# A change to a kernel

A Trainium2 kernel in raw Bass. Each change is traced through the code before it is run; then its result is given, and at the end why.

## The inputs

From the reference program:

~~~python
D_MODEL = 1024
BATCH = 1
SEQ = 256
DEPTH = 1
DIFF_HEADS = D_MODEL // 256
DIFF_QK_DIM = 64
DIFF_V_DIM = 2 * DIFF_QK_DIM
DIFF_WIDTH = DIFF_HEADS * DIFF_V_DIM
MOBA_HEADS = D_MODEL // 128
MOBA_HEAD_DIM = 64
MOBA_WIDTH = MOBA_HEADS * MOBA_HEAD_DIM
MOBA_BLOCK = 256
MOBA_TOPK = 3
MIX_WIDTH = DIFF_WIDTH + MOBA_WIDTH
Q_BLOCK = 128
DIFF_QK_COLS = DIFF_HEADS * 2 * DIFF_QK_DIM
IN_COLS = 2 * DIFF_QK_COLS + DIFF_WIDTH + 3 * MOBA_WIDTH
REL_BUCKETS = 32
REL_MAX_DIST = 128
N_BIAS_COLS = 2 * DIFF_HEADS + MOBA_HEADS
PEER_HEADS = 8
PEER_NKEYS = 128
PEER_N_EXPERTS = PEER_NKEYS * PEER_NKEYS
PEER_KEY_DIM = 128
PEER_TOPK = 16
PEER_CHUNK = 128
NORM_EPS = 1e-6
NEG_INF = -1e30
kernel_name = 'hymba_diffattn_moba_peer_block'
_drawn_inputs = setup_inputs
def setup_inputs(seed: int = 0) -> dict:
    key = jax.random.key(seed)
    ks = jax.random.split(key, 18)
    D = D_MODEL
    f32 = jnp.float32
    nrm = lambda k, shape, s: jax.random.normal(k, shape, f32) * s
    return {
        'x': nrm(ks[0], (BATCH, SEQ, D), 1.0),
        'c': nrm(ks[1], (BATCH, D), 1.0),
        'rel_bias': nrm(ks[2], (REL_BUCKETS, N_BIAS_COLS), 0.5),
        'w_ada': nrm(ks[3], (DEPTH, D, 6 * D), D ** -0.5),
        'b_ada': nrm(ks[4], (DEPTH, 6 * D), 0.02),
        'norm1_g': 1.0 + nrm(ks[5], (DEPTH, D), 0.05),
        'w_in': nrm(ks[6], (DEPTH, D, IN_COLS), D ** -0.5),
        'diff_lambda': nrm(ks[7], (DEPTH, 4, DIFF_QK_DIM), 0.1),
        'diff_subln_g': 1.0 + nrm(ks[8], (DEPTH, DIFF_V_DIM), 0.05),
        'w_out': nrm(ks[9], (DEPTH, MIX_WIDTH, D), MIX_WIDTH ** -0.5),
        'norm2_g': 1.0 + nrm(ks[10], (DEPTH, D), 0.05),
        'peer_wq': nrm(ks[11], (DEPTH, D, PEER_HEADS * 2 * PEER_KEY_DIM), D ** -0.5),
        'peer_keys': nrm(ks[12], (DEPTH, PEER_HEADS, 2, PEER_NKEYS, PEER_KEY_DIM), PEER_KEY_DIM ** -0.5),
        'peer_u': nrm(ks[13], (DEPTH, PEER_N_EXPERTS, D), D ** -0.5),
        'peer_v': nrm(ks[14], (DEPTH, PEER_N_EXPERTS, D), PEER_HEADS ** -0.5),
        'final_g': 1.0 + nrm(ks[15], (D,), 0.05),
    }
def setup_inputs(seed=0):
    import zlib
    import numpy as np
    out = dict(_drawn_inputs(seed))
    spreads = {}
    factors = {}
    for name, (base, spread) in spreads.items():
        noise = np.random.default_rng([zlib.crc32(name.encode()), seed]).standard_normal(out[name].shape)
        drawn = base * np.exp(spread * noise) if base else spread * noise
        out[name] = __import__('jax').numpy.asarray(drawn.astype(out[name].dtype))
    for name, factor in factors.items():
        out[name] = (out[name] * factor).astype(out[name].dtype)
    return out
~~~

## The kernel

This version passes the check below. Parts that the changes do not touch are left out, as marked.

~~~python
from contextlib import ExitStack
import concourse.bass as bass
from concourse import mybir
P = 128
D = 1024
SEQ = 256
DC = D // P
TT = SEQ // P
DIFF_HEADS = 4
MOBA_HEADS = 8
DH = 64
GW = 256
# ... lines 13 to 21 left out
BLOCKS = 128
STREAM = 2 * BLOCKS
RAW = 5
HI = 3
WS = 3
WHOLE = 6
HALVED = (7, 8)
SPLIT = {"win0": 3, "win1a": 6}
LATE = 11
LAST = 4
EXP_AT = 38
POOL_LOW = 46
# ... lines 34 to 39 stand in the diff
NG = SEQ // GT
GP = 2
GATE_SCALE = 2.0 ** 14
EPS = 1e-6
MASKED = -1e30
LAMBDA_INIT = 0.8 - 0.6
QK_SCALE = DH ** -0.5
TABLE = P - 1 + SEQ
LOG_BUCKETS = [16, 19, 21, 24, 27, 31, 35, 40, 46, 52, 59, 67, 77, 87, 99, 113]
PIECE = DC * D
ALU = mybir.AluOpType
ACT = mybir.ActivationFunctionType
# ... lines 52 to 60 left out
def hybrid_peer_layer(nc, x, c_col, c_row, rel_t, w_mod, w_gate, cols, b_row, lam, final_g,
                      w_in, w_out, wq, keys_t, u_t, v_b, out):
    base = (nc.sbuf_base + 31) // 32 * 32
    with ExitStack() as ctx:
        ctx.enter_context(nc.sbuf_tensor("arena", [P, 52900], F32))
        def at(name, word, shape, dt=F32):
            return nc.alloc_sbuf_tensor_at(name, shape, dt, offset=base + 4 * word)
        def sem(name):
            return ctx.enter_context(nc.semaphore(name))
        R = [0, PIECE, 2 * PIECE, 3 * PIECE, 4 * PIECE]
        RAW0, X0, M0, G20, S0 = 40960, 45056, 47104, 51200, 52224
        act = at("act", 0, [P, BLOCKS, SEQ])
# ... lines 73 to 79 left out
        place = {"win0": R[4], "win1a": R[1] + 4096, "win1b": R[0], "win2": R[2], "wo": R[4], "wq0": R[2], "wq1": R[0]}
        wide_of = {n: D // 2 if n in ("win1a", "win1b") else D for n in place}
        full = {n: at(n, w, [P, DC, wide_of[n]]) for n, w in place.items()}
        low_of = {n: at(n + "_low", place[n], [P, DC, wide_of[n]], F32R) for n in ("win0", "win1a", "win1b", "win2", "wo", "wq0", "wq1")}
        first_high = {"win0": [at(f"win0_high{n}", R[3] + 1024 + 2048 * n, [P, D], F32R) for n in range(2)],
                      "win1a": [at(f"win1a_high{n}", R[3] + 6144 + 512 * n, [P, D // 2], F32R) for n in range(2)]}
        step_high = [at(f"step_high{n}", w, [P, DC, GW], F32R) for n, w in enumerate((R[3] + 4096, R[4]))]
        high_of = [at(f"high{n}", w, [P, DC, GW], F32R) for n, w in enumerate((R[3], R[3] + 2048, M0))]
        hh = at("hh", R[1], [P, 2, DC, SEQ], F32R)
        logit = at("logit", R[1] + 4096, [P, 2, 2, SEQ])
        prob = at("prob", R[1] + 5120, [P, 2, 2, SEQ])
        probT = at("probT", R[1] + 6144, [P, 2, 4, P])
        g1b = at("g1b", R[1] + 7168, [P, D])
        qk = at("qk", R[3], [P, 2 * PAIRS, SEQ])
# ... lines 94 to 98 left out
        qT = at("qT", R[3] + 4096, [P, LISTS, SEQ])
# ... lines 100 to 114 left out
        end_split = at("end_split", 9216, [P, 2, SEQ], F32R)
        peer = at("peer", 4096, [P, TT, D])
        hi_t = at("hi", R[4], [P, HI, D], F32R)
        h2r = at("h2r", R[4] + 4096, [P, 2, DC, SEQ], F32R)
        corr = at("corr", R[4] + 2048, [P, 2, 2, SEQ])
# ... lines 120 to 129 left out
        hT = at("hT", RAW0 + 2048, [P, DC, SEQ])
        xs = at("xs", X0, [P, TT, D])
        bias = at("bias", M0, [P, MAPS, SEQ])
        diff_out = at("diff_out", M0, [P, TT, 512])
        head_junk = at("head_junk", M0 + 1024, [P, TT * DIFF_HEADS, P])
        keys = at("keys", M0 + 2048, [P, LISTS, KEYS])
        wsplit = at("wsplit", M0, [P, WS, 2, SEQ], F32R)
        gelu_out = at("gelu_out", M0 + 1024, [P, 2, SEQ])
        iota_t = at("iota_t", M0, [P, GQ, KEYS, PT], F16)
        oh2 = at("oh2", M0 + 256, [P, 2, GQ, KEYS, PT], F16)
        keys_h = at("keys_h", M0 + 768, [P, 2, SEQ], F16)
        chosenT = at("chosenT", M0 + 1536, [P, 3, SEQ])
# ... lines 142 to 147 stand in the diff
        ones = at("ones", S0 + 256, [P, P])
        small = [S0 + 384]
        def sm(name, shape):
            n = 1
            for s in shape[1:]:
                n *= s
            t = at(name, small[0], shape)
            small[0] += (n + 7) // 8 * 8
            return t
        ccol = sm("ccol", [P, DC])
        cact = sm("cact", [P, DC])
        small_cols = sm("small_cols", [P, 6 * DC + 1])
# ... lines 160 to 174 left out
        rsum = sm("rsum", [P, UNITS, 2])
        eps_col = sq[:, 3, 0:1]
        rlam = sm("rlam", [P, TT * DIFF_HEADS])
        hsq = sm("hsq", [P, TT * DIFF_HEADS])
        hrs = sm("hrs", [P, TT * DIFF_HEADS])
        assert small[0] <= S0 + 676
        banks = ctx.enter_context(nc.psum_tensor("banks", [P, 8, 512], F32))
        bank = [banks[:, n, :] for n in range(8)]
        scratch = nc.dram_tensor("bias_table", [MAPS, TABLE], F32, kind="Internal")
        c_in, small_in, lam_sem, rel_in, g1row_in, g2row_in, fin_in = map(
            sem, ("c_in", "small_in", "lam_sem", "rel_in", "g1row_in", "g2row_in", "fin_in"))
        x_in = [sem(f"x_in{t}") for t in range(TT)]
# ... lines 187 to 193 stand in the diff
        table_built, table_out, out_done = map(sem, ("table_built", "table_out", "out_done"))
        bias_in = [sem(f"bias_in{n}") for n in range(2)]
        const_ready, ones_ready, pool_step = map(sem, ("const_ready", "ones_ready", "pool_step"))
        cact_ready, squared, rooted, lam_exp, lam_ready = map(
            sem, ("cact_ready", "squared", "rooted", "lam_exp", "lam_ready"))
        v_step = sem("v_step")
        ada_step, sc2_read, sh2_read = map(sem, ("ada_step", "sc2_read", "sh2_read"))
        line_ready, line_spread = map(sem, ("line_ready", "line_spread"))
        crow_in, crow_ready, sc1_ready, sh1_ready, mod_ready = map(
            sem, ("crow_in", "crow_ready", "sc1_ready", "sh1_ready", "mod_ready"))
        var_ready, acc_ready, rows_ready, rows_read = map(sem, ("var_ready", "acc_ready", "rows_ready", "rows_read"))
        row_high = {n: sem(f"{n}_row_high") for n in ("win0", "win1a")}
        row_low = {n: sem(f"{n}_row_low") for n in ("win0", "win1a")}
        hh_high, hh_low, step_ready, step_low = map(sem, ("hh_high", "hh_low", "step_ready", "step_low"))
        chunk_done = sem("chunk_done")
        rstd_ready, xn_ready = map(sem, ("rstd_ready", "xn_ready"))
        xT_ready, hT_ready, proj_out = map(sem, ("xT_ready", "hT_ready", "proj_out"))
        group_high, group_low, out_low, query_low, group_done = map(
            sem, ("group_high", "group_low", "out_low", "query_low", "group_done"))
        scores_ready, logits_ready, max_ready, exp_done, attn_ready = map(
            sem, ("scores_ready", "logits_ready", "max_ready", "exp_done", "attn_ready"))
        pT_ready, pT_out, pv_done, pv_out, head_sq, nat_ready = map(
            sem, ("pT_ready", "pT_out", "pv_done", "pv_out", "head_sq", "nat_ready"))
        mixT_ready, mix_high, mix_split, x1_ready = map(sem, ("mixT_ready", "mix_high", "mix_split", "x1_ready"))
        first_rows_done, second_left, second_right = map(sem, ("first_rows_done", "second_left", "second_right"))
        x2T_ready, h2T_even, h2T_odd, h2_high, h2_split = map(
            sem, ("x2T_ready", "h2T_even", "h2T_odd", "h2_high", "h2_split"))
        q_out, q_corr, q_sum, s_ready, s_out = map(sem, ("q_out", "q_corr", "q_sum", "s_ready", "s_out"))
        gate_max, gate_exp, chosen_ready, cT_ready, cT_out = map(
# ... lines 223 to 228 stand in the diff
            sem, ("wh_ready", "wl_ready", "peer_ready", "x2_ready", "final_ready", "weighed", "right_ready"))
        block = ctx.enter_context(nc.Block())
        GROUPS = [(n, col) for n in ("win0", "win1a", "win1b", "win2", "wo", "wq0", "wq1")
                  for col in range(0, wide_of[n], GW)]
        N_IN, N_OUT = 12, 4
        WO, WQ = N_IN, N_IN + N_OUT
        GIVES = [(kind, n * (GW if kind == "v" else 2)) for n in range(4) for kind in "qkv"]
        STEPS = [(g, e, quarter) for g in range(WHOLE, N_IN) for e in range(2) for quarter in range(4)]
        FIRST = 4
        FILL = [4] * LATE
        assert FIRST + sum(FILL) == len(STEPS) and len(FILL) == LATE
        def steps_at(a):
# ... lines 241 to 246 stand in the diff
            return a // 8, a // 2 % TT, a // 4 % 2 * 2 + a % 2
        def score_banks(a):
            return (4, 5) if a % 2 else (0, 1)
        def pT_bank(a):
            return 3 if a == UNITS - 2 else 2
        def whole_bank(g):
            return (0, 1, 2, 5, 6, 7)[g]
        def x_place(c):
            return 3 + c // 2 % 2, c % 2 * SEQ
        def high_at(n):
            return end_high[:, :] if n == STREAM - 1 else hi_t[:, n % HI, :]
        def split_at(j):
            return end_split[:, :, :] if j == BLOCKS - 1 else wsplit[:, j % WS]
# ... lines 260 to 263 left out
        def gated_before(n):
            return GT * min(max(n - GATE_AT, 0), NG)
        def g_bank(g):
            return (6, 7, 2, 3)[g % 4]
        def place_pairs(c):
            return c // 2, c % 2 * SEQ
# ... lines 270 to 272 left out
        def _(sp):
            def load(name, dst, src):
                sp.dma_start(dst[:, :, :], src).then_inc(loaded[name], 16)
# ... lines 276 to 282 left out
            def load_win(c):
                sp.dma_start(full["win0"][:, c, :], w_in[0][:, c, :]).then_inc(win0_in[c], 16)
                sp.dma_start(full["win1a"][:, c, :], w_in[1][:, c, 0:D // 2]).then_inc(win1a_in[c], 16)
            def load_bias(kind):
                m = kind * UNITS // 2
                sp.dma_start(bias[:, m:m + MAPS // 2, :],
                             bass.AP(tensor=scratch, offset=m * TABLE, ap=[[1, P], [TABLE, MAPS // 2], [1, SEQ]])
# ... lines 290 to 330 left out
            for n in range(STREAM):
                if n >= RAW:
                    sp.wait_ge(block_used, n - RAW + 1)
                sp.dma_start(raw[n % RAW][:, :], u_t[n] if n < BLOCKS else v_b[n - BLOCKS]
                             ).then_inc(raw_full[n % RAW], 16)
            sp.wait_ge(wl_ready, BLOCKS)
            sp.wait_ge(wh_ready, BLOCKS)
# ... lines 338 to 349 left out
        def _(pool):
# ... lines 351 to 361 left out
            for n, lo in enumerate(LOG_BUCKETS):
                hi = (LOG_BUCKETS + [SEQ])[n + 1]
# ... lines 364 to 383 left out
        def _(sc):
# ... lines 385 to 395 left out
            nc.scalar.activation(crow[:, 0:512], bank[0], ACT.Copy).then_inc(crow_ready, 1)
# ... lines 397 to 400 left out
            for half in range(2):
                cols = slice(half * 512, (half + 1) * 512)
                for t in range(TT):
                    last = nc.scalar.activation(nat[:, t, cols], xs[:, t, cols], ACT.Copy, scale=rstd[:, 0, t:t + 1])
                last.then_inc(xn_ready, 1)
            def high_group(w):
# ... lines 407 to 409 left out
                nc.scalar.activation(high_slot(w)[:, :, :], full[name][:, :, col:col + GW], ACT.Copy
                                     ).then_inc(group_high, 1)
            def high_columns(dst, a, b, nth, place, src_ready, even, odd, done):
# ... lines 413 to 416 left out
                nc.scalar.activation(hT[:, c, :], bank[n][:, col:col + SEQ], ACT.Identity, scale=a[:, 0, c:c + 1],
# ... lines 418 to 420 left out
                nc.scalar.activation(dst[:, 0, c:c + 2, :], hT[:, c:c + 2, :], ACT.Copy).then_inc(done, 1)
            def proj_copy(g):
# ... lines 423 to 425 left out
                if kind == "v":
# ... lines 427 to 429 left out
                    nc.scalar.activation(v[:, :, n:n + GW], src.rearrange("p (t n) -> p t n", t=TT), ACT.Copy
                                         ).then_inc(proj_out, 1)
                else:
                    n += PAIRS if kind == "k" else 0
                    nc.scalar.activation(qk[:, n:n + 2, :].rearrange("p a s -> p (a s)"), src, ACT.Copy,
                                         scale=QK_SCALE if kind == "q" else 1.0).then_inc(proj_out, 1)
            def step_part(n):
# ... lines 437 to 439 left out
                nc.scalar.activation(step_high[n][:, :, :], full[name][:, :, col:col + GW], ACT.Copy
# ... lines 441 to 450 left out
            def pT_copy(a):
# ... lines 452 to 456 left out
                nc.scalar.activation(probT[:, a % 2, 0:n, :].rearrange("p n q -> p (n q)"),
                                     bank[pT_bank(a)][:, 0:n * P], ACT.Copy).then_inc(pT_out, 1)
            def mix_high_part(b):
                sc.wait_ge(mixT_ready, 2 * b + 2)
                nc.scalar.activation(hh[:, 0, 2 * b:2 * b + 2, :], bank[b].rearrange("p (c s) -> p c s", c=2),
                                     ACT.Copy, scale=sub08[:, 0:1] if 2 * b < DIFF_HEADS else 1.0).then_inc(mix_high, 1)
            for c in range(DC):
                n, col = x_place(c)
                sc.wait_ge(mod_ready, c + 1)
                sc.wait_ge(xT_ready, c // 2 * 2 + 2)
                nc.scalar.activation(hT[:, c, :], bank[n][:, col:col + SEQ], ACT.Identity, scale=a1[:, 0, c:c + 1],
                                     bias=a1[:, 1, c:c + 1]).then_inc(hT_ready, 1)
                sc.wait_ge(hT_ready, c + 1)
                nc.scalar.activation(hh[:, 0, c, :], hT[:, c, :], ACT.Copy).then_inc(hh_high, 1)
                for name, landed in (("win0", win0_in), ("win1a", win1a_in)):
# ... lines 472 to 478 stand in the diff
            nc.scalar.activation(lexp[:, :], lsum[:, :], ACT.Exp).then_inc(lam_exp, 1)
            for g in range(WHOLE):
                proj_copy(g)
            exps(0)
            step_part(0)
            for a in range(UNITS):
                if a == 1:
                    step_part(1)
                if a + 1 < UNITS:
                    exps(a + 1)
                for g in done_at(a) if a < LATE else []:
                    proj_copy(g)
# ... lines 491 to 493 left out
                if a == 8:
                    sc.wait_ge(pv_done, 8)
                    nc.scalar.activation(diff_out[:, :, :], banks[:, 6:8, :], ACT.Copy).then_inc(pv_out, 1)
# ... lines 497 to 524 left out
            nc.scalar.activation(nat[:, 0, :], xs[:, 0, :], ACT.Copy, scale=rstd[:, 1, 0:1]).then_inc(xn_ready, 1)
# ... lines 526 to 528 left out
            nc.scalar.activation(nat[:, 1, D // 2:D], xs[:, 1, D // 2:D], ACT.Copy, scale=rstd[:, 1, 1:2]
                                 ).then_inc(second_right, 1)
            for b in range(DC // 2):
                high_columns(h2r, a2, b, DC + 1, place_h2, x2T_ready, h2T_even, h2T_odd, h2_high)
            high_group(WQ + 2)
            for g in range(LISTS // 2):
                sc.wait_ge(group_done, WQ + g + 1)
                if g < 2:
                    nc.scalar.activation(qT[:, 2 * g:2 * g + 2, :].rearrange("p a s -> p (a s)"), bank[4 + g],
                                         ACT.Copy).then_inc(q_out, 1)
                else:
# ... lines 540 to 542 left out
                    nc.scalar.activation(corr[:, g % 2, :, :], banks[:, b:b + 2, SEQ:2 * SEQ], ACT.Copy
# ... lines 544 to 546 left out
            warm_table(0, ACT.Gelu)
            def high(n):
                sc.wait_ge(raw_full[n % RAW], 16 * (n // RAW + 1))
                if n == HI - 1:
                    sc.wait_ge(q_sum, LISTS // 2 - 2)
                if n == STREAM - 1:
                    sc.wait_ge(block_used, BLOCKS + 48)
                elif n >= HI:
                    sc.wait_ge(block_used, n - HI + 1)
                nc.scalar.activation(high_at(n), raw[n % RAW][:, :], ACT.Copy).then_inc(high_ready, 1)
            for g in range(TT * LISTS // 4):
                t, l = g % 2, 4 * (g // 2)
                sc.wait_ge(s_ready, g + 1)
                nc.scalar.activation(score[:, t, l:l + 4, :].rearrange("p l n -> p (l n)"), bank[s_bank(g)],
                                     ACT.Copy).then_inc(s_out, 1)
                if g in (3, 5, 7):
# ... lines 563 to 568 stand in the diff
                if before:
                    if n >= GATE_AT + 3:
                        sc.wait_ge(late_act, n - GATE_AT - 2)
                    last = nc.scalar.activation(gelu_out[:, n % 2, 0:before], bank[4 + n % 2][:, 0:before], ACT.Gelu)
# ... lines 573 to 578 stand in the diff
                nc.scalar.activation(act[:, n:BLOCKS, g * GT:(g + 1) * GT],
                                     bank[g_bank(g)].rearrange("p (k j) -> p j k", k=GT)[:, n:BLOCKS, :],
                                     ACT.Copy).then_inc(gates_out, 1)
            def whigh(j):
                if j == 0:
                    sc.wait_ge(gates_out, NG)
                if j == 2:
                    sc.wait_ge(late_act, BLOCKS - 1 - GATE_AT)
                if j >= WS and j < BLOCKS - 1:
# ... lines 588 to 593 stand in the diff
                    gelu(n - 1)
                if 0 <= n - 2 - GATE_AT < NG:
                    keep_gates(n - 2 - GATE_AT)
                if n == EXP_AT:
                    for t in range(TT):
                        sc.wait_ge(gate_max, t + 1)
                        nc.scalar.activation(gate[:, t, :, :], gate[:, t, :, :], ACT.Exp).then_inc(gate_exp, 1)
                if n + 1 >= BLOCKS and n + 1 < STREAM:
                    whigh(n + 1 - BLOCKS)
            warm_table(1, ACT.Sqrt)
            sc.wait_ge(x2_ready, 1)
            nc.scalar.activation(end_junk[:, 0, :], xs[:, 0, :], ACT.Square, scale=D ** -0.5,
# ... lines 606 to 618 left out
            nc.scalar.activation(xs[:, 1, D // 2:D], peer[:, 1, D // 2:D], ACT.Copy, scale=rstd[:, 2, 1:2]
                                 ).then_inc(right_ready, 1)
        @block.tensor
        def _(pe):
            def to_columns(src, done, chunks, place, scaled=False):
                for c in chunks:
                    for t in range(TT):
                        b, col = place(c)
                        dst, here = bank[b][:, col + t * P:col + (t + 1) * P], src[:, t, c * P:(c + 1) * P]
                        if scaled:
                            last = nc.tensor.matmul(dst, here, diag[:, t, :], start=True, stop=True)
                        else:
                            last = nc.tensor.transpose(dst, here, ident[:, :])
                    last.then_inc(done, 1)
            def mod_row(src, half, dst):
                return nc.tensor.matmul(dst, ones[:, :], src[:, half * 512:half * 512 + 512], start=True, stop=True)
            def query_high(w, dst, e, chunks, first, parts=(0, 1)):
                high, out = high_slot(w), dst[:, e * 256:(e + 1) * 256]
                for c in chunks:
                    for part in parts:
                        nc.tensor.matmul(out, high[:, c, e * P:(e + 1) * P], h2r[:, part, c, :],
                                         start=(first and c == 0 and part == 0), stop=False, skip_group_check=True)
            def query_lows(w, dst):
                name, col = GROUPS[w]
                low = low_of[name]
                for e in range(2):
                    pe.wait_ge(query_low, 2 * (w - WQ) + 1 + e)
                    for c in range(DC):
                        last = nc.tensor.matmul(dst[:, e * 256:(e + 1) * 256], low[:, c, col + e * P:col + (e + 1) * P],
                                                h2r[:, 0, c, :], start=False, stop=(c == DC - 1), skip_group_check=True)
                last.then_inc(group_done, 1)
            def query_wide(w, g):
                high, (name, col) = high_slot(w), GROUPS[w]
                pe.wait_ge(group_high, w - WO + 1)
                for e in range(2):
                    both = bank[query_banks(g) + e].rearrange("p (k s) -> p k s", k=2)
                    for c in range(DC):
                        nc.tensor.matmul(both, high[:, c, e * P:(e + 1) * P], h2r[:, :, c, :], start=(c == 0), stop=False,
                                         skip_group_check=True)
                for e in range(2):
                    pe.wait_ge(group_low, 2 * (g - 2) + 1 + e)
                    for c in range(DC):
                        last = nc.tensor.matmul(bank[query_banks(g) + e][:, 0:SEQ],
                                                low_of[name][:, c, col + e * P:col + (e + 1) * P], h2r[:, 0, c, :],
                                                start=False, stop=(c == DC - 1), skip_group_check=True)
# ... lines 664 to 666 left out
            def out_high(g, e, chunks):
                high = high_slot(WO + g)
                out, here = out_place(g, e), slice(e * P, (e + 1) * P)
                for c in chunks:
                    for part in range(2):
                        nc.tensor.matmul(out, hh[:, part, c, here], high[:, c, :],
                                         start=((e == 0 or g == N_OUT - 1) and c == 0 and part == 0), stop=False,
                                         skip_group_check=True)
# ... lines 675 to 678 left out
            def out_low_half(g, e):
# ... lines 680 to 682 left out
                for c in range(DC):
                    last = nc.tensor.matmul(out, hh[:, 0, c, here], low[:, c, col:col + GW],
                                            start=False, stop=(c == DC - 1), skip_group_check=True)
# ... lines 686 to 696 left out
            def plain(g, e, chunks, dst, first, final):
                name, col = GROUPS[g]
                out = dst[:, e * 256:(e + 1) * 256]
                for c in chunks:
                    if GIVES[g][0] == "v":
                        last = nc.tensor.matmul(out, hT[:, c, e * P:(e + 1) * P], full[name][:, c, col:col + GW],
                                                start=(first and c == 0 and e == 0), stop=(c == DC - 1),
                                                skip_group_check=True)
                    else:
                        last = nc.tensor.matmul(out, full[name][:, c, col + e * P:col + (e + 1) * P], hT[:, c, :],
                                                start=(first and c == 0 and e == 0), stop=(c == DC - 1),
                                                skip_group_check=True)
# ... lines 709 to 711 left out
            def halved_step(g, e, quarter):
# ... lines 713 to 723 left out
                for c in chunks:
                    for part in range(2):
                        if tokens:
                            nc.tensor.matmul(out, hh[:, part, c, part_of], high[:, c, :],
                                             start=(e == 0 and c == 0 and part == 0), stop=False, skip_group_check=True)
                        else:
                            nc.tensor.matmul(out, high[:, c, part_of], hh[:, part, c, :],
                                             start=(e == 0 and c == 0 and part == 0), stop=False, skip_group_check=True)
                if quarter == 0:
                    pe.wait_ge(step_low, 2 * n + (2 if tokens else e + 1))
                for c in chunks:
                    if tokens:
                        last = nc.tensor.matmul(out, hh[:, 0, c, part_of], low[:, c, col:col + GW],
                                                start=False, stop=(c == DC - 1), skip_group_check=True)
                    else:
                        last = nc.tensor.matmul(out, low[:, c, col + e * P:col + (e + 1) * P], hh[:, 0, c, :],
                                                start=False, stop=(c == DC - 1), skip_group_check=True)
# ... lines 741 to 750 left out
            def in_halves(g, e, c):
# ... lines 752 to 756 left out
                if GIVES[g][0] == "v":
                    here = slice(e * P, (e + 1) * P)
                    for part in range(2):
                        nc.tensor.matmul(out, hh[:, part, c, here], high[:, col:col + GW], start=False, stop=False,
                                         skip_group_check=True)
                    pe.wait_ge(row_low[name], c - SPLIT[name] + 1)
                    last = nc.tensor.matmul(out, hh[:, 0, c, here], low[:, col:col + GW], start=False, stop=(c == DC - 1),
                                            skip_group_check=True)
                else:
                    for part in range(2):
                        nc.tensor.matmul(out, high[:, cols], hh[:, part, c, :], start=False, stop=False,
                                         skip_group_check=True)
                    pe.wait_ge(row_low[name], c - SPLIT[name] + 1)
                    last = nc.tensor.matmul(out, low[:, cols], hh[:, 0, c, :], start=False, stop=(c == DC - 1),
                                            skip_group_check=True)
                if e == 1 and c == DC - 1:
                    last.then_inc(group_done, 1)
                return last
            def whole_chunk(c):
                pe.wait_ge(hT_ready, c + 1)
                order = (4, 5, 0, 1, 2, 3) if SPLIT["win0"] <= c < SPLIT["win1a"] else range(WHOLE)
                for g in order:
# ... lines 779 to 785 stand in the diff
                        pe.wait_ge(hh_high, c + 1)
                        pe.wait_ge(hh_low, c - SPLIT["win0"] + 1)
                        for e in range(2):
                            last = in_halves(g, e, c)
                if c < DC - 1:
                    last.then_inc(chunk_done, 1)
            pe.wait_ge(ones_ready, 1)
            pe.wait_ge(line_ready, 1)
            for half in range(2):
                nc.tensor.matmul(bank[half], ones[0:1, :], c_line[0:1, half * 512:half * 512 + 512], start=True, stop=True
                                 ).then_inc(line_spread, 1)
            pe.wait_ge(const_ready, 2)
            pe.wait_ge(xn_ready, 1)
# ... lines 799 to 941 left out
                    last = nc.tensor.matmul(bank[s_bank(g)][:, e * P:(e + 1) * P], qT[:, l, t * P:(t + 1) * P],
                                            keys[:, l, :], start=True, stop=True)
                last.then_inc(s_ready, 1)
            def low_ready(n):
                if n in SORT_LOW:
                    pe.wait_ge(vector_low, SORT_LOW.index(n) + 1)
                elif n < POOL_LOW:
                    pe.wait_ge(pool_low, n + 1 - len([k for k in SORT_LOW if k < n]))
                else:
                    pe.wait_ge(vector_low, len(SORT_LOW) + n - POOL_LOW + 1)
            def u_block(n):
                pe.wait_ge(high_ready, n + 1)
# ... lines 954 to 967 stand in the diff
                if g >= 4:
                    pe.wait_ge(gates_out, g - 3)
                for k in range(GT):
                    for e in range(GP):
                        last = nc.tensor.matmul(bank[g_bank(g)][:, k * KEYS:(k + 1) * KEYS], oh1[:, g % 2, k // PT, :, k % PT],
                                                oh2g[:, g % 2, e, k // PT, :, k % PT], start=(e == 0), stop=(e == GP - 1))
                last.then_inc(gates_ready, 1)
            def v_high(j, t):
                n = BLOCKS + j
                for e in range(2):
                    for half in range(2):
                        nc.tensor.matmul(bank[2 * t + half][:, :], split_at(j)[:, e, t * P:(t + 1) * P],
                                         high_at(n)[:, half * 512:half * 512 + 512],
                                         start=(j == 0 and e == 0), stop=False, skip_group_check=True)
            def v_low(j, t):
                n = BLOCKS + j
                for half in range(2):
                    last = nc.tensor.matmul(bank[2 * t + half][:, :], split_at(j)[:, 0, t * P:(t + 1) * P],
                                            lo_t[n % RAW][:, half * 512:half * 512 + 512],
                                            start=False, stop=(j == BLOCKS - 1), skip_group_check=True)
                return last
            def v_ready(j):
                pe.wait_ge(high_ready, BLOCKS + j + 1)
                pe.wait_ge(wh_ready, j + 1)
                pe.wait_ge(wl_ready, j + 1)
            def v_block(j):
# ... lines 994 to 996 left out
                low_ready(BLOCKS + j)
                for t in range(TT):
                    last = v_low(j, t)
                last.then_inc(block_used, 1)
            def v_part(j, t, half):
                n = BLOCKS + j
                cols = slice(half * 512, (half + 1) * 512)
                for e in range(2):
                    nc.tensor.matmul(bank[2 * t + half][:, :], split_at(j)[:, e, t * P:(t + 1) * P],
                                     high_at(n)[:, cols], start=False, stop=False, skip_group_check=True)
                return nc.tensor.matmul(bank[2 * t + half][:, :], split_at(j)[:, 0, t * P:(t + 1) * P],
                                        lo_t[n % RAW][:, cols], start=False, stop=(j == BLOCKS - 1),
                                        skip_group_check=True)
            pe.wait_ge(s_out, 6)
            for n in range(BLOCKS):
# ... lines 1012 to 1018 left out
                if 0 <= n - GATE_AT < NG:
                    gates(n - GATE_AT)
# ... lines 1021 to 1023 left out
            for j in range(BLOCKS - LAST):
                v_block(j)
            for j in range(BLOCKS - LAST, BLOCKS):
                v_ready(j)
                low_ready(BLOCKS + j)
# ... lines 1029 to 1031 left out
            for half in range(2):
                for j in range(BLOCKS - LAST, BLOCKS):
# ... lines 1034 to 1036 left out
        def _(ve):
# ... lines 1038 to 1043 left out
            def add_chunk(dst, w, c, done=None):
                if c == 0:
                    ins = nc.vector.tensor_scalar(dst[:, :], w, cact[:, 0:1], None, ALU.mult)
                else:
                    ve.wait_ge(ada_step, ada_steps[0])
                    ins = nc.vector.scalar_tensor_tensor(out=dst[:, :], in0=w, scalar=cact[:, c:c + 1],
                                                         in1=dst[:, :], op0=ALU.mult, op1=ALU.add)
# ... lines 1051 to 1055 left out
            def mod_chunk(w, a, kind, col, c):
                return nc.vector.tensor_tensor_reduce(out=w[:, c, :], in0=w[:, c, :], in1=crow[:, :], scale=1.0,
                                                      scalar=bcol[:, col, c:c + 1], op0=ALU.mult, op1=ALU.add,
                                                      accum_out=a[:, kind, c:c + 1])
            def gate_sum(dst, name, w, chunks):
                for c in chunks:
                    if name == "g2":
                        if c == 0:
                            ve.wait_ge(loaded[name], 16)
                        add_chunk(dst, w[:, c, :], c, acc_ready)
                    else:
                        if c % (DC // 2) == 0:
                            ve.wait_ge(loaded[name + "ab"[c // (DC // 2)]], 16)
                        add_chunk(dst, w[c // (DC // 2)][:, c % (DC // 2), :], c, acc_ready)
            def mod2(name, w, kind, chunks, done):
                for c in chunks:
                    if c == 0 or (name == "sc2" and c == DC // 2):
                        ve.wait_ge(loaded[name + "ab"[c // (DC // 2)]], 16)
                    nc.vector.tensor_tensor_reduce(out=w[c // (DC // 2)][:, c % (DC // 2), :],
                                                   in0=w[c // (DC // 2)][:, c % (DC // 2), :], in1=crow[:, :], scale=1.0,
                                                   scalar=bcol[:, kind + 2, c:c + 1], op0=ALU.mult, op1=ALU.add,
                                                   accum_out=a2[:, kind, c:c + 1]).then_inc(done, 1)
            def modulate(a, n, c):
                nc.vector.scalar_tensor_tensor(out=a[:, 0, c], in0=a[:, 0, c], scalar=1.0, in1=gain[:, n, c],
                                               op0=ALU.add, op1=ALU.mult).then_inc(mod_ready, 1)
            def odd_chunk(a, b, nth, place, src_ready, odd):
# ... lines 1082 to 1085 left out
                nc.vector.tensor_scalar(hT[:, c, :], bank[n][:, col:col + SEQ], a[:, 0, c:c + 1], a[:, 1, c:c + 1],
                                        ALU.mult, ALU.add).then_inc(odd, 1)
            def rest(dst, b, high, done):
                two = slice(2 * b, 2 * b + 2)
                ve.wait_ge(high, b + 1)
                nc.vector.tensor_tensor(dst[:, 1, two, :], hT[:, two, :], dst[:, 0, two, :].bitcast(F32),
# ... lines 1092 to 1095 left out
            link(nc.vector.tensor_tensor_reduce(out=nat[:, 1, :], in0=xs[:, 1, :], in1=xs[:, 1, :], scale=1.0,
                                                scalar=0.0, op0=ALU.mult, op1=ALU.add, accum_out=sq[:, 0, 1:2]))
            ve.wait_ge(squared, 1)
            nc.vector.tensor_scalar(sq[:, 0, :], sq[:, 0, :], 1.0 / D, EPS, ALU.mult, ALU.add
# ... lines 1100 to 1116 left out
            def halves(c):
                for name in ("win0", "win1a"):
# ... lines 1119 to 1127 left out
            for c in range(2, DC):
                mod_columns(c)
                if c > SPLIT["win0"]:
# ... lines 1131 to 1134 left out
            for c in range(SPLIT["win0"]):
# ... lines 1136 to 1145 left out
            for n in range(2):
                nc.vector.tensor_tensor_reduce(out=lam_t[:, n, :], in0=lam_in[:, 2 * n * DH:(2 * n + 1) * DH],
                                               in1=lam_in[:, (2 * n + 1) * DH:(2 * n + 2) * DH], scale=1.0,
                                               scalar=0.0, op0=ALU.mult, op1=ALU.add,
                                               accum_out=lsum[:, n:n + 1]).then_inc(lam_ready, 1)
            ve.wait_ge(lam_exp, 1)
            link(nc.vector.scalar_tensor_tensor(out=neglam[:, :], in0=lexp[:, 1:2], scalar=-LAMBDA_INIT,
                                                in1=lexp[:, 0:1], op0=ALU.add, op1=ALU.subtract))
            nc.vector.tensor_scalar(sub08[:, :], sub, 1.0 - LAMBDA_INIT, None, ALU.mult)
            def logits(a):
# ... lines 1156 to 1164 left out
                nc.vector.tensor_tensor(logit[:, a % 2, :, 0:nk], banks[:, b0:b0 + 2, 0:nk],
                                        bias[:, m0:m0 + 2, 0:nk][:, :, ::-1], ALU.add).then_inc(logits_ready, 1)
# ... lines 1167 to 1169 left out
            def combine(a):
# ... lines 1171 to 1177 left out
                nc.vector.scalar_tensor_tensor(out=prob[:, a % 2, 0, 0:nk], in0=prob[:, a % 2, 0, 0:nk],
                                               scalar=rsum[:, a, 0:1], in1=prob[:, a % 2, 1, 0:nk],
                                               op0=ALU.mult, op1=ALU.add).then_inc(attn_ready, 1)
# ... lines 1181 to 1190 left out
            for a in range(UNITS):
# ... lines 1192 to 1199 left out
                if a == 10:
                    ve.wait_ge(head_sq, TT * DIFF_HEADS)
                    nc.vector.tensor_scalar(hsq[:, :], hsq[:, :], 1.0 / P, EPS, ALU.mult, ALU.add
                                            ).then_inc(var_ready, 1)
                if a in (LATE, LATE + 1):
# ... lines 1205 to 1208 left out
                    nc.vector.tensor_tensor(g1b[:, cols], bank[3], g1b[:, cols], ALU.add).then_inc(rows_read, 1)
# ... lines 1210 to 1250 left out
            def residual(g):
# ... lines 1252 to 1255 left out
                nc.vector.tensor_tensor(xs[:, :, cols], xs[:, :, cols], nat[:, :, cols], ALU.add
# ... lines 1257 to 1267 left out
            def last_residual(t):
# ... lines 1269 to 1275 left out
                nc.vector.tensor_tensor(xs[:, t, cols], xs[:, t, cols], nat[:, t, cols], ALU.add).then_inc(x1_ready, 1)
                ve.wait_ge(x1_ready, N_OUT + t)
                ve.wait_ge(squared, 1 + TT)
                nc.vector.tensor_tensor_reduce(out=nat[:, t, cols], in0=xs[:, t, cols], in1=xs[:, t, cols],
                                               scale=1.0 / D, scalar=sq_cols[:, t, 0:1], op0=ALU.mult, op1=ALU.add,
# ... lines 1281 to 1294 left out
            for b in range(DC // 2):
# ... lines 1296 to 1299 left out
                if b:
                    rest(h2r, b - 1, h2_high, h2_split)
            rest(h2r, DC // 2 - 1, h2_high, h2_split)
# ... lines 1303 to 1305 left out
            def query_sum(g):
                b = query_banks(g)
                ve.wait_ge(q_corr, g - 1)
                nc.vector.tensor_tensor(qT[:, 2 * g:2 * g + 2, :], banks[:, b:b + 2, 0:SEQ], corr[:, g % 2, :, :],
                                        ALU.add).then_inc(q_sum, 1)
# ... lines 1311 to 1318 left out
            link(nc.vector.tensor_tensor(g2b[:, :], banks[:, 0:2, :].rearrange("p b n -> p (b n)"), g2b[:, :], ALU.add))
# ... lines 1320 to 1337 left out
            for t in range(TT):
# ... lines 1339 to 1345 left out
                link(nc.vector.tensor_tensor(cand[:, :, :, :], spread(halves_v[:, 0], 3, TOPK),
                                             spread(halves_v[:, 1], 2, TOPK), ALU.add))
# ... lines 1348 to 1357 left out
                for half in range(2):
# ... lines 1359 to 1363 left out
                    link(nc.vector.tensor_reduce(chosen[:, t, half, :], hit[:, :, :, :], AX.X, ALU.add))
# ... lines 1365 to 1367 left out
            link(nc.vector.tensor_reduce(gsum[:, :, :], gate[:, :, :, :], AX.X, ALU.add))
# ... lines 1369 to 1386 left out
                last.then_inc(onehot_ready, 1)
            def gate_acts(g):
                n = GATE_AT + g + 1
                ve.wait_ge(gates_ready, g + 1)
                ve.wait_ge(act_out, n)
                src = bank[g_bank(g)].rearrange("p (k j) -> p j k", k=GT)
                toks = slice(g * GT, (g + 1) * GT)
                nc.vector.tensor_tensor(act[:, 0:n, toks], src[:, 0:n, :], act[:, 0:n, toks], ALU.mult
                                        ).then_inc(gates_used, 1)
            def late(n):
                before = gated_before(n)
                ve.wait_ge(act_out, n + 1)
# ... lines 1399 to 1404 stand in the diff
                                        ALU.subtract).then_inc(wl_ready, 1)
            low(POOL_LOW)
            low(POOL_LOW + 1)
            link(nc.vector.tensor_copy(iota_t[:, :, :, :], spread(spread(iota[:, :], 1, GQ), 3, PT)))
            for t in range(TT):
                ve.wait_ge(cT_ready, t + 1)
                nc.vector.tensor_copy(chosenT[:, :, t * P:(t + 1) * P],
                                      bank[6 + t][:, 0:3 * P].rearrange("p (k q) -> p k q", k=3)
                                      ).then_inc(cT_out, 1)
            ve.wait_ge(cT_out, TT)
            nc.vector.tensor_copy(keys_h[:, :, :], chosenT[:, 0:2, :])
            link(nc.vector.tensor_copy(part_h[:, 0, :], chosenT[:, 2, :]))
            link(nc.vector.tensor_tensor(part_h[:, 1, :], chosenT[:, 2, :], part_h[:, 0, :], ALU.subtract))
            for n in range(POOL_LOW, STREAM):
                if n == GATE_AT - 2:
# ... lines 1420 to 1425 stand in the diff
                    gate_acts(n - 1 - GATE_AT)
                if n + 2 < STREAM:
                    low(n + 2)
                if n + 2 == BLOCKS + 1:
                    ve.wait_ge(late_act, BLOCKS - 2 - GATE_AT)
                    wlow(0)
                if n == BLOCKS:
                    ve.wait_ge(late_act, BLOCKS - 1 - GATE_AT)
                if n + 2 > BLOCKS and n + 2 < STREAM:
                    wlow(n + 2 - BLOCKS)
            ve.wait_ge(wl_ready, BLOCKS)
            def end_residual(t, cols, nth):
# ... lines 1438 to 1440 left out
                nc.vector.tensor_tensor(xs[:, t, cols], xs[:, t, cols], peer[:, t, cols], ALU.add).then_inc(x2_ready, 1)
# ... lines 1442 to 1452 left out
            nc.vector.tensor_scalar(sq[:, 2, 1:2], sq_cols[:, 1, 0:1], EPS, None, ALU.add).then_inc(var_ready, 1)
# ... lines 1454 to 1463 left out
def kernel(x, c, rel_bias, w_ada, b_ada, norm1_g, w_in, diff_lambda, diff_subln_g,
# ... lines 1465 to 1479 left out
    rows = {
# ... lines 1481 to 1495 left out
        "u_t": np.ascontiguousarray(np.asarray(peer_u)[0].reshape(P, BLOCKS, DC, P).transpose(1, 3, 2, 0)
                                    ).reshape(BLOCKS, P, D),
        "v_b": np.ascontiguousarray(np.asarray(peer_v)[0].reshape(P, BLOCKS, D).transpose(1, 0, 2)),
# ... lines 1499 to 1501 left out
    out = nc.dram_tensor("out", (SEQ, D), F32, kind="ExternalOutput").ap()
    hybrid_peer_layer(nc, out=out, **aps)
    r = run_bass_kernel_spmd(nc, [{f"in_{k}": a for k, a in rows.items()}], core_ids=[0])
    return r.results[0]["out"].reshape(1, SEQ, D)
~~~

## The check

Each version is built for the chip and then run in the instruction-level simulator with its race detector on. The run must end, and the outputs must be finite and agree with the reference within bounds. A version can fail by a data race, a semaphore race, a deadlock, NaN or inf, wrong values, a read of memory that it has not written, or a refusal by the build. The simulator fills memory that was never written with NaN and refuses most reads of bytes that still belong to an earlier tile. The race detector takes semaphore waits and drains, with what follows from them, as order. Queue order serves between TensorE's matmuls and transposes, except in the row-tile case below; on another engine it does not order a compute instruction's write after an earlier compute instruction's read, whatever the distance. It also counts as data races, when nothing orders them, two engines on one PSUM bank and 32-partition quadrant, reads included; two matmuls from different row tiles of one tiling mode into one bank and quadrant; and two Pool instructions in which different Q7 cores both read or both write the same 16 partitions, the cores being counted from each operand's start partition. A wait on an engine's compute instruction covers its earlier compute instructions. Most reads of SBUF or PSUM bytes last written under another tensor's name are refused, padding included.

## Change 1, to the kernel above

~~~diff
--- before.py
+++ after.py
@@ -34,6 +34,7 @@
 SORT_LOW = (15, 19, 24, 42)
 TURN_AT = 47
 GATE_AT = 53
+WIDE_FROM = 118
 GT = 4
 PT = 2
 GQ = GT // PT
@@ -142,6 +143,8 @@
         part_h = at("part_h", M0 + 2304, [P, GP, SEQ], F16)
         oh1 = at("oh1", M0 + 2560, [P, 2, GQ, KEYS, PT], F16)
         oh2g = at("oh2g", M0 + 3072, [P, 2, GP, GQ, KEYS, PT], F16)
+        u_part = at("u_part", M0 + 2560, [P, 2, SEQ])
+        u_sum = at("u_sum", M0 + 3072, [P, 2, SEQ])
         g2b = at("g2b", G20, [P, D])
         ident = at("ident", S0, [P, P])
         iota = at("iota", S0 + 128, [P, P])
@@ -187,7 +190,7 @@
         shift_in = [sem(f"shift_in{c}") for c in range(DC)]
         scale_in = [sem(f"scale_in{c}") for c in range(DC)]
         win0_in = [sem(f"win0_in{c}") for c in range(DC)]
-        win1a_in = [sem(f"win1a_in{c}") for c in range(DC)]
+        win1a_in = [sem(f"win1a_in{c}") if c in (0, 5, 6, 7) else win0_in[c] for c in range(DC)]
         names = ("win1b", "win2", "g1a", "g1b", "sc2a", "sc2b", "sh2a", "wo", "wq0", "g2", "wq1", "keys")
         loaded = {n: sem(f"loaded_{n}") for n in names}
         raw_full = [sem(f"raw_full{n}") for n in range(RAW)]
@@ -223,6 +226,7 @@
             sem, ("gate_max", "gate_exp", "chosen_ready", "cT_ready", "cT_out"))
         high_ready, pool_low, vector_low, block_used, act_out, late_act = map(
             sem, ("high_ready", "pool_low", "vector_low", "block_used", "act_out", "late_act"))
+        part_out, summed = map(sem, ("part_out", "summed"))
         second_ready, onehot_ready, gates_ready, gates_used, gates_out = map(
             sem, ("second_ready", "onehot_ready", "gates_ready", "gates_used", "gates_out"))
         wh_ready, wl_ready, peer_ready, x2_ready, final_ready, weighed, right_ready = map(
@@ -241,6 +245,8 @@
             return STEPS[FIRST + sum(FILL[:a]):FIRST + sum(FILL[:a + 1])]
         def done_at(a):
             return [g for g, e, quarter in steps_at(a) if (e, quarter) == (1, 3)]
+        def win_count(c):
+            return 16 if c in (0, 5, 6, 7) else 32
         def high_slot(w):
             return high_of[(w - WO) % 3]
         def unit(a):
@@ -472,7 +478,7 @@
                     if c >= SPLIT[name]:
                         if c >= SPLIT[name] + 2:
                             sc.wait_ge(chunk_done, c - 1)
-                        sc.wait_ge(landed[c], 16)
+                        sc.wait_ge(landed[c], win_count(c))
                         nc.scalar.activation(first_high[name][c % 2][:, :], full[name][:, c, :], ACT.Copy
                                              ).then_inc(row_high[name], 1)
             sc.wait_ge(lam_ready, 2)
@@ -563,6 +569,11 @@
                     high((g - 3) // 2)
             def gelu(n):
                 before = gated_before(n)
+                if WIDE_FROM <= n < BLOCKS - 1:
+                    sc.wait_ge(late_act, n - GATE_AT - 2)
+                    sc.wait_ge(summed, n - WIDE_FROM + 1)
+                    nc.scalar.activation(gelu_out[:, n % 2, :], u_sum[:, n % 2, :], ACT.Gelu).then_inc(act_out, 1)
+                    return
                 sc.wait_ge(block_used, n + 1)
                 if n == GATE_AT:
                     sc.wait_ge(cT_out, TT)
@@ -573,6 +584,11 @@
                 if before < SEQ:
                     last = nc.scalar.activation(act[:, n, before:SEQ], bank[4 + n % 2][:, before:SEQ], ACT.Gelu)
                 last.then_inc(act_out, 1)
+            def copy_part(n):
+                sc.wait_ge(block_used, n + 1)
+                if n >= WIDE_FROM + 2:
+                    sc.wait_ge(summed, n - WIDE_FROM - 1)
+                nc.scalar.activation(u_part[:, n % 2, :], bank[4 + n % 2][:, SEQ:2 * SEQ], ACT.Copy).then_inc(part_out, 1)
             def keep_gates(g):
                 n = GATE_AT + g + 1
                 sc.wait_ge(gates_used, g + 1)
@@ -588,6 +604,8 @@
                     sc.wait_ge(block_used, BLOCKS + j - WS + 1)
                 nc.scalar.activation(split_at(j)[:, 0, :], act[:, j, :], ACT.Copy).then_inc(wh_ready, 1)
             for n in range(1, STREAM):
+                if WIDE_FROM <= n - 1 < BLOCKS - 1:
+                    copy_part(n - 1)
                 if HI <= n + 1 < STREAM:
                     high(n + 1)
                 if n <= BLOCKS:
@@ -779,7 +797,7 @@
                     name = GROUPS[g][0]
                     if c < SPLIT[name]:
                         if g in (0, 4):
-                            pe.wait_ge((win0_in if name == "win0" else win1a_in)[c], 16)
+                            pe.wait_ge((win0_in if name == "win0" else win1a_in)[c], win_count(c))
                         for e in range(2):
                             last = plain(g, e, [c], bank[whole_bank(g)], True, e == 1 and c == DC - 1)
                     else:
@@ -954,14 +972,18 @@
                 if n >= 2:
                     pe.wait_ge(act_out, n - 1)
                 dst = bank[4 + n % 2][:, 0:SEQ]
+                both = bank[4 + n % 2].rearrange("p (k s) -> p k s", k=2)
                 for c in range(DC):
                     w = hi_t[:, n % HI, c * P:(c + 1) * P]
-                    nc.tensor.matmul(dst, w, h2r[:, 0, c, :], start=(c == 0), stop=False)
-                    nc.tensor.matmul(dst, w, h2r[:, 1, c, :], start=False, stop=False)
+                    if WIDE_FROM <= n < BLOCKS - 1:
+                        nc.tensor.matmul(both, w, h2r[:, :, c, :], start=(c == 0), stop=False, skip_group_check=True)
+                    else:
+                        nc.tensor.matmul(dst, w, h2r[:, 0, c, :], start=(c == 0), stop=False)
+                        nc.tensor.matmul(dst, w, h2r[:, 1, c, :], start=False, stop=False)
                 low_ready(n)
                 for c in range(DC):
                     last = nc.tensor.matmul(dst, lo_t[n % RAW][:, c * P:(c + 1) * P], h2r[:, 0, c, :],
-                                            start=False, stop=(c == DC - 1))
+                                            start=False, stop=(c == DC - 1), skip_group_check=(WIDE_FROM <= n < BLOCKS - 1))
                 last.then_inc(block_used, 1)
             def gates(g):
                 pe.wait_ge(onehot_ready, g + 1)
@@ -1399,6 +1421,12 @@
                 ve.wait_ge(gates_out, min(n - GATE_AT, NG))
                 nc.vector.tensor_tensor(act[:, n, 0:before], gelu_out[:, n % 2, 0:before], act[:, n, 0:before], ALU.mult
                                         ).then_inc(late_act, 1)
+            def add_parts(n):
+                ve.wait_ge(part_out, n - WIDE_FROM + 1)
+                if n >= WIDE_FROM + 2:
+                    ve.wait_ge(act_out, n - 1)
+                nc.vector.tensor_tensor(u_sum[:, n % 2, :], bank[4 + n % 2][:, 0:SEQ], u_part[:, n % 2, :], ALU.add
+                                        ).then_inc(summed, 1)
             def wlow(j):
                 ve.wait_ge(wh_ready, j + 1)
                 nc.vector.tensor_tensor(split_at(j)[:, 1, :], act[:, j, :], split_at(j)[:, 0, :].bitcast(F32),
@@ -1420,6 +1448,8 @@
                     onehots(0)
                 if 0 < n + 1 - GATE_AT < NG:
                     onehots(n + 1 - GATE_AT)
+                if WIDE_FROM <= n - 1 < BLOCKS - 1:
+                    add_parts(n - 1)
                 if GATE_AT < n - 1 < BLOCKS:
                     late(n - 1)
                 if 0 <= n - 1 - GATE_AT < NG:
~~~

### Trace

1. Hunks in order.
- `WIDE_FROM = 118`: a constant.
- `u_part` at M0+2560 and `u_sum` at M0+3072, each [P, 2, 256] F32, in the words of `oh1` and `oh2g`.
- `win1a_in[c]` becomes `win0_in[c]` for c = 1..4.
- New semaphores `part_out` and `summed`.
- `win_count(c)`: 16 for c in (0, 5, 6, 7), else 32. It replaces 16 in one ScalarE wait and one TensorE wait.
- `gelu(n)`: an early branch for n = 118..126, reading `u_sum`.
- `copy_part(n)`: ScalarE, bank 4+n%2 columns 256:512 to `u_part`.
- The ScalarE loop calls `copy_part(n - 1)` first in the trip.
- `u_block`: 512-column matmuls for n = 118..126, and `skip_group_check` on the lows.
- `add_parts(n)`: VectorE, bank columns 0:256 plus `u_part` to `u_sum`. It is called before `late(n - 1)`.

2. Do shared load semaphores race? `load_win(c)` issues two DMAs, each +16. For c = 1 both raise `win0_in[1]`, total 32. TensorE at c = 1, g = 0 waits 32, and at g = 4 waits 32 on the same semaphore. At c = 3, g = 4 waits 32, and ScalarE's `landed[3]` for win0 waits 32. At c = 5 win1a has its own semaphore, both counts 16. At c = 6, 7 ScalarE waits 16 on each separate one. The Trainium skill's DMA page warns that two DMAs in flight on one semaphore let an intermediate value pass early; 32 is the full sum of both, so no partial fill meets it. Every printed wait on these went through `win_count`. Waits inside lines 276 to 282 or 1119 to 1127, if any, are left out. Semaphores: four go, two come.

3. Bytes of the new buffers. `oh1` is 2·2·128·2 = 1024 halves = 512 words, M0+2560..3072. `oh2g` is 2048 halves = 1024 words, M0+3072..4096. `u_part` takes 2560..3072 and `u_sum` 3072..3584. `part_h` ends at 2304+256 = 2560, `chosenT` at 1536+768 = 2304, `wsplit` at 1536. No live tenant other than the one-hots is touched by printed placements; some placements are left out. The arena does not grow.

4. Are the one-hots dead? NG = 64, so the last `gates(63)` runs on TensorE at n = 116, and the last `onehots(63)` on VectorE at n = 115. `copy_part(118)` waits `block_used` 119, which `u_block(118)`'s last matmul raises. TensorE matmuls complete in program order, so the reads in `gates(63)` are over. Those waited for `onehot_ready`, so VectorE's writes are over as well. `add_parts(118)` waits `part_out` 1, inheriting the same chain. That settles the WAR and WAW on both aliases.

5. Who writes before the reads? `u_part` slot n%2 is written in full by `copy_part(n)` and read after `part_out` n-117. `u_sum` is written in full by `add_parts(n)` and read after `summed` n-117. Both under their own names.

6. Slot reuse. n = 118 and 119 use slots 0 and 1. `copy_part(120)` waits `summed` 1, that is `add_parts(118)`, the reader of slot 0. `add_parts(120)` waits `act_out` 119, that is `gelu(118)`, the reader of `u_sum` slot 0. Middle n = 122: `summed` 3 is `add_parts(120)`; `act_out` 121 is `gelu(120)`. Last n = 126: `summed` 7 is `add_parts(124)`; `act_out` 125 is `gelu(124)`. Final totals are 9 and 9, each from one engine.

7. `gelu_out`: `late(m)` raises `late_act` to m-53. `gelu(118)` waits 118-55 = 63, which is `late(116)`, the last reader of slot 0. `gated_before(118)` = 4·min(65, 64) = 256, so the old code too would write only `gelu_out`. One `act_out` per n remains. The dropped `block_used` wait follows from `summed`.

8. PSUM banks. n = 118 writes bank 4 whole. Could TensorE for n = 120 overwrite it early? `u_block(120)` waits `act_out` 119, hence `gelu(118)`, hence `summed` 1, hence both the VectorE read and, through `part_out`, the ScalarE read. ScalarE and VectorE on the same bank: `add_parts(n)` starts only after `copy_part(n)` completed, and the next ScalarE read of that bank is behind `u_block(n+2)`. For n = 127, bank 5 was last read for n = 125; `act_out` 126 covers it. While TensorE writes n+1 the readers are in the other bank. Gates use banks 6, 7, 2, 3 and the v sums 0..3.

9. Values. `start` at c = 0 spans 512 columns, one bank, setting bits for both halves. Columns 0:256 get hi·h2hi then lo·h2hi; 256:512 get hi·h2lo. The sum equals the former accumulation. Operands are F32R with the same `[P, 2, 256]` shape that `query_wide` uses, and N = 512 fits. The right half never sees `stop=True`, also as in `query_wide`, and checking is skipped. For n = 127 a checked `start` comes to bank 5 after the unstopped right half of n = 125. Does that trip a group check? The skill states no such hardware rule: `last_mm` has no effect and `first_mm` clears the bank's bits. The bookkeeping of such a check is not printed; n = 125's matmuls all skipped it, and its left half ended with stop.

10. Operand rules. `add_parts` has one PSUM input and one SBUF input, both F32, output SBUF. `copy_part` reads PSUM on ScalarE. All legal.

11. Deadlock, trip n = 119. ScalarE: `copy_part(118)` needs `block_used` 119. `u_block(118)` needs `high(118)` (ScalarE trip 117), `low(118)` (VectorE trip 116) and `act_out` 117 (`gelu(116)`, trip 117). All are earlier. Then comes `high(120)`, and `gelu(118)` waits `summed` 1. VectorE reaches `add_parts(118)` at trip 119, after `low(120)` at trip 118, which needs `high(120)`; ScalarE issued that before `gelu(118)`. Had `high` stood after `gelu`, a cycle would exist; it does not. `late(118)` then waits `act_out` 119, which is free to arrive.

12. Last trips. ScalarE trip 127: `copy_part(126)`, `high(128)`, `gelu(126)`, `whigh(0)`. VectorE trip 127: `add_parts(126)`, `late(126)` reaching `late_act` 73, `low(129)`, `wlow(0)`. `low(129)` needs `high(129)` of ScalarE trip 128, which waits only `block_used` 127. Trip 128 takes the old path for 127: `gelu(127)` waits `block_used` 128 and `late_act` 72. `whigh(2)` waits 74, from `late(127)` at VectorE trip 128. No cycle appears.

13. Weighing. No fault stands in the printed lines. The riskiest new access is `u_part` over `oh1`, closed by `sc.wait_ge(block_used, n + 1)`; bank reuse is closed by `pe.wait_ge(act_out, n - 1)`. What remains is a left-out wait on `win0_in` and the checked start at n = 127. The forecast is a pass.

Verdict before the run: it passes the check (chance of passing: 88 in 100).

### Result

The version passed the check. It also gave the right result on a Trainium2 chip.

## Why change 1 passed

A near version deadlocked:

~~~text
DeadlockException: Deadlock detected!
simulate(): machine quiescent with 8 timeline(s) still parked — deadlock:
  Core 0: ACT waits for DVE, DVE waits for ACT.
  Core 0: ACT is stuck at I-2185 (Activation, kernel.py:575): summed (Sem241) is 9 and must be >= 10. DVE I-11998 (TensorTensor, kernel.py:1428) would add 1, but comes 2 instructions after I-11995, where DVE is stuck.
  Core 0: DVE is stuck at I-11995 (TensorTensor, kernel.py:1432): wh_ready (Sem247) is 1 and must be >= 2. ACT I-2186 (Activation, kernel.py:605) would add 1, but comes 1 instruction after I-2185, where ACT is stuck; 126 more instructions would add to it.
[cut]
~~~

From that version to this one:

~~~diff
--- before.py
+++ after.py
@@ -570,5 +570,5 @@
             def gelu(n):
                 before = gated_before(n)
-                if n >= WIDE_FROM:
+                if WIDE_FROM <= n < BLOCKS - 1:
                     sc.wait_ge(late_act, n - GATE_AT - 2)
                     sc.wait_ge(summed, n - WIDE_FROM + 1)
@@ -605,5 +605,5 @@
                 nc.scalar.activation(split_at(j)[:, 0, :], act[:, j, :], ACT.Copy).then_inc(wh_ready, 1)
             for n in range(1, STREAM):
-                if WIDE_FROM <= n - 1 < BLOCKS:
+                if WIDE_FROM <= n - 1 < BLOCKS - 1:
                     copy_part(n - 1)
                 if HI <= n + 1 < STREAM:
@@ -976,5 +976,5 @@
                 for c in range(DC):
                     w = hi_t[:, n % HI, c * P:(c + 1) * P]
-                    if n >= WIDE_FROM:
+                    if WIDE_FROM <= n < BLOCKS - 1:
                         nc.tensor.matmul(both, w, h2r[:, :, c, :], start=(c == 0), stop=False, skip_group_check=True)
                     else:
@@ -984,5 +984,5 @@
                 for c in range(DC):
                     last = nc.tensor.matmul(dst, lo_t[n % RAW][:, c * P:(c + 1) * P], h2r[:, 0, c, :],
-                                            start=False, stop=(c == DC - 1), skip_group_check=(n >= WIDE_FROM))
+                                            start=False, stop=(c == DC - 1), skip_group_check=(WIDE_FROM <= n < BLOCKS - 1))
                 last.then_inc(block_used, 1)
             def gates(g):
@@ -1449,5 +1449,5 @@
                 if 0 < n + 1 - GATE_AT < NG:
                     onehots(n + 1 - GATE_AT)
-                if WIDE_FROM <= n - 1 < BLOCKS:
+                if WIDE_FROM <= n - 1 < BLOCKS - 1:
                     add_parts(n - 1)
                 if GATE_AT < n - 1 < BLOCKS:
~~~

The tightest place is the handover at n = 127. VectorE's trip 127 ends with `wlow(n + 2 - BLOCKS)`, that is `wlow(1)`, which waits `wh_ready` 2. ScalarE raises that in `whigh(1)`, in its trip 128 after `gelu(127)`.

In the near version `gelu(127)` took the wide branch and waited `summed` 10. Only `add_parts(127)` gives it, at the start of VectorE's trip 128, behind `wlow(1)`. The message shows this ring: ACT I-2185 sees `summed` 9, and DVE I-11995 sees `wh_ready` 1. The missing increments come from DVE I-11998 and ACT I-2186, each behind the stuck instruction of its own queue.

The passing code bounds both the gelu branch and the `add_parts` call with `BLOCKS - 1`. `gelu(127)` then needs `block_used` 128 and `late_act` 72. The latter comes from `late(125)` in VectorE's trip 126, before `wlow(1)`. Wide blocks are 118 to 126, nine in all, and `summed` ends at 9.

Block 126 is safe: `add_parts(126)` stands before both `wlow` calls of trip 127. The deciding rule, that an engine's instructions wait behind its earlier ones, comes from the message ("comes 2 instructions after"); the positions come from the code.

The trace in hindsight. Steps 11 and 12 carry the deadlock verdict, but the deciding pair was not traced.

Step 12 is incomplete: it lists trip 127 of VectorE as "`low(129)`, `wlow(0)`". The trip also issues `wlow(1)`, since 129 > 128, and that waits `wh_ready` 2 from ScalarE's trip 128. "No cycle appears" is true, but this wait was not tested.

Step 12 is also false in "which waits only `block_used` 127": `high(129)` first waits `raw_full[4]` for 16·26 = 416.

The result settles the checked start at n = 127 from step 9: the check accepted it. It also settles the left-out waits on the shared `win0_in`, on which step 2 was open, and the left-out placements of step 3, as far as the simulator's check and the chip run reach.

To carry over. When a two-engine handshake is added inside software-pipelined loops, list every call of the last trips on both engines, including the next phase's prefetches such as `wlow(1)`, and check that no producer stands behind a wait that its consumer's queue must satisfy later.
